# A change to a kernel

A Trainium2 kernel in raw Bass. Each change is traced through the code before it is run; then its result is given, and at the end why.

## The inputs

From the reference program:

~~~python
D_MODEL = 1024
BATCH = 1
SEQ = 4096
DEPTH = 1
CHUNK = 64
HEAD_DIM = 64
A_Q_HEADS = 8
A_KV_HEADS = 2
A_GROUP = A_Q_HEADS // A_KV_HEADS
A_WINDOW = 128
A_BACK_CHUNKS = A_WINDOW // CHUNK - 1
A_WIDTH = A_Q_HEADS * HEAD_DIM
A_KV_WIDTH = A_KV_HEADS * HEAD_DIM
B_HEADS = 8
B_BACK_CHUNKS = 8
B_MAX_REL = 128
B_WIDTH = B_HEADS * HEAD_DIM
N_BRANCHES = 2
ROT_DIM = HEAD_DIM // 4
ROPE_THETA = 500000.0
EPS = 1e-5
NEG_INF = -1e30
IN_SPLITS = [A_WIDTH, A_KV_WIDTH, A_KV_WIDTH, A_WIDTH,
             B_WIDTH, B_WIDTH, B_WIDTH, B_WIDTH,
             D_MODEL, D_MODEL]
IN_TOTAL = int(sum(IN_SPLITS))
kernel_name = "hybrid_swa_sink_chunked_relpos_block"
_drawn_inputs = setup_inputs
def setup_inputs(seed: int = 0) -> dict:
    key = jax.random.key(seed)
    ks = jax.random.split(key, 12)
    f32 = jnp.float32
    x = jax.random.normal(ks[0], (BATCH, SEQ, D_MODEL), f32)
    norm_g = 1.0 + 0.02 * jax.random.normal(ks[1], (DEPTH, D_MODEL), f32)
    w_in = jax.random.normal(ks[2], (DEPTH, D_MODEL, IN_TOTAL), f32) * D_MODEL ** -0.5
    a_sinks = 0.5 * jax.random.normal(ks[3], (DEPTH, A_Q_HEADS), f32)
    b_rel_bias = 0.1 * jax.random.normal(ks[4], (DEPTH, B_HEADS, 2 * B_MAX_REL + 1), f32)
    w_br_a = jax.random.normal(ks[5], (DEPTH, A_WIDTH, D_MODEL), f32) * A_WIDTH ** -0.5
    w_br_b = jax.random.normal(ks[6], (DEPTH, B_WIDTH, D_MODEL), f32) * B_WIDTH ** -0.5
    gate_bias = 0.02 * jax.random.normal(ks[7], (DEPTH, N_BRANCHES, D_MODEL), f32)
    w_out = jax.random.normal(ks[8], (DEPTH, D_MODEL, D_MODEL), f32) * D_MODEL ** -0.5
    final_g = 1.0 + 0.02 * jax.random.normal(ks[9], (D_MODEL,), f32)
    return {"x": x, "norm_g": norm_g, "w_in": w_in, "a_sinks": a_sinks,
            "b_rel_bias": b_rel_bias, "w_br_a": w_br_a, "w_br_b": w_br_b,
            "gate_bias": gate_bias, "w_out": w_out, "final_g": final_g}
def setup_inputs(seed=0):
    import zlib
    import numpy as np
    out = dict(_drawn_inputs(seed))
    spreads = {}
    factors = {'norm_g': 8.0, 'a_sinks': 8.0, 'b_rel_bias': 8.0, 'gate_bias': 8.0, 'final_g': 2.85}
    for name, (base, spread) in spreads.items():
        noise = np.random.default_rng([zlib.crc32(name.encode()), seed]).standard_normal(out[name].shape)
        drawn = base * np.exp(spread * noise) if base else spread * noise
        out[name] = __import__('jax').numpy.asarray(drawn.astype(out[name].dtype))
    for name, factor in factors.items():
        out[name] = (out[name] * factor).astype(out[name].dtype)
    return out
~~~

## The kernel

This version passes the check below. Parts that the changes do not touch are left out, as marked.

~~~python
import concourse.bass as bass
from concourse import mybir
import numpy as np
FP32 = mybir.dt.float32
FP32R = mybir.dt.float32r
BF16 = mybir.dt.bfloat16
ALU = mybir.AluOpType
ACT = mybir.ActivationFunctionType
AX = mybir.AxisListType
P = 128
D = 1024
KT = D // P
SEQ = 4096
BLK = 512
TT = BLK // P
NBLK = SEQ // BLK
HD = 64
HALF_ROT = HD // 8
PAIRS = 4
SETS = 2 * PAIRS
CHUNK = 64
A_KEYS = 2 * P
B_KEYS = 5 * P
B_HALF = B_KEYS // 2
BACK = B_KEYS // P - 1
NEG = -1e30
EPS = 1e-5
SCALE = HD ** -0.5
ORDER = [4, 0, 5, 1, 6, 2, 7, 3]
POS = {s: n for n, s in enumerate(ORDER)}
A_TURNS = [[(0, 0), (1, 0)], [(0, 1), (1, 1)], [(0, 2), (1, 2)], [(0, 3), (1, 3), (0, -1), (1, -1)]]
B_TURNS = [[(0, -3), (1, -3)], [(0, -2)], [(1, -2)], [(0, -1)], [(1, -1)], [(0, 0)], [(1, 0)], [(0, 1)],
           [(1, 1)], [(0, 2), (1, 2)], [(0, -4), (1, -4), (0, 3), (1, 3)]]
A_BURSTS = [[0], [1], [2], [3, -1]]
B_BURSTS = [[-1], [-3], [-2], [0], [1], [2], [-4, 3]]
A_OUT = (0, 1, 1, 0)
B_OUT = (1, 0, 0, 1, 0, 1, 0, 0, 0, 1, 1)
RING = 6
FOLD = 32
def turns_of(s):
    return A_TURNS if s < PAIRS else B_TURNS
def bursts_of(s):
    return A_BURSTS if s < PAIRS else B_BURSTS
def queries_of(s, j):
    back = 1 if s < PAIRS else BACK
    t0, t1 = max(j, 0), min(TT - 1, j + back)
    return t0, t1 - t0 + 1
def segments(s, u, first):
    out, col = [], 0
    for hh, j in turns_of(s)[u]:
        if first and j < 0:
            continue
        t0, n = queries_of(s, j)
        out.append((hh, j, t0, n, col))
        col += n * P
    assert col <= BLK
    return out
def weight_tiles():
    names = ("k4 q4 k0 q0 v0 z4 k5 q5 z0 q1 k6 z5 q6 k7 q2 z1 z6 q7 z2 ga0 q3 z7 gb0 z3 "
             "ga1 gb1 ga2 gb2")
    tiles = [("vt", kk) for kk in range(O_TILES)] + [(t[:-1], int(t[-1])) for t in names.split()]
    for d in range(KT):
        tiles.append(("br", d))
        if d + AHEAD < KT:
            tiles += [("ga", d + AHEAD), ("gb", d + AHEAD)]
    return tiles + [("o", e) for e in range(KT)]
AHEAD = 3
HALVES = 2
O_TILES = KT // HALVES
V_BANK = 1
Z_TH = 2 * AHEAD - 1
SQUARED_AT = (4, 5, 8, 10)
SPREAD_AT = 12
BROADCAST_AT = 17
NORMED_AT = 18
G_OUT_AT = 24
TILES = weight_tiles()
NW = len(TILES)
assert NW % 2 == 0 and len(set(TILES)) == NW
O_BANKED = 2
A_BEATS = "T0 X2 F G F T1 X3 F H D T2 S0 V0 V1 F E0 T3 F C F S1 V2 V3 F E1 F F S2 L F E2 F F S3 N"
B_BEATS = "F X3 G F T0 F H D T1 F T2 F T3 C F T4 F T5 S0 S1 V0 V1 V2 F T6 E0 F T7 E1 L F T8 F T9 F T10 N S2 S3 V3 V4 V5 V6"
LAST_BEATS = "T0 X2 F G F T1 X3 F H D T2 V0 V1 F T3 F C L V2 V3 F F N F F F F F"
BEATS_QUARTERS = 12
EARLY = 2
FIRST_SCORES = (9, 12, 15, 18)
ROW_PARTS = 4
SPLIT_AT = (3, 1)
KEPT = range(PAIRS - 1, SETS)
QUARTERS = 4
def block_plan():
    plan = []
    def tile(name, n):
        i = TILES.index((name, n))
        return [[("mm", i, c)] for c in range(QUARTERS - 1)] + [[("mm", i, QUARTERS - 1), ("job", name, n)]]
    def tiles(first, last):
        return [g for t in TILES[TILES.index(first):TILES.index(last) + 1] for g in tile(*t)]
    q4, k, q, v = tile("q", 4), tile("k", 0), tile("q", 0), tile("v", 0)
    lead = [[("mm", n, c)] for n in range(O_TILES) for c in range(QUARTERS)]
    lead[0] = [("claim_v",), *lead[0]]
    lead[-1] = [*lead[-1], ("v_out",)]
    lead += [*tile("k", 4), *q4, *k, [*q[0], ("rope_in_k", 0)], q[1], q[2], [("rope_k", 0), *q[3]],
             [*v[0], ("rope_in", 0)], v[1], v[2], [("rope", 0), *v[3]]]
    for t in range(TT):
        at_ = QUARTERS * O_TILES + FIRST_SCORES[t]
        lead[at_] = [("scores", ORDER[0], t), *lead[at_]]
        lead[at_ + 1] = [*lead[at_ + 1], ("exps", ORDER[0], t)]
    lead[-1] = [*lead[-1], ("keep_k", ORDER[0])]
    for t in range(TT):
        lead[2 * t + 1] = [*lead[2 * t + 1], ("square", t)]
        lead[2 * t + 7] = [*lead[2 * t + 7], ("finish", t)]
        lead[2 * t + 11] = [*lead[2 * t + 11], ("store", t)]
    for steps in lead:
        plan += steps
    fill = tiles(("z", ORDER[0]), ("gb", AHEAD - 1))
    first_fill = TILES.index(("z", ORDER[0]))
    fill[1] = [("turn_v", 0), *fill[1]]
    for i in range(first_fill, TILES.index(("gb", AHEAD - 1)) + 1):
        name, s = TILES[i]
        at_ = QUARTERS * (i - first_fill + 1)
        if name == "q" and s < PAIRS:
            fill[at_] = [*fill[at_], ("rope_in", s)]
            fill[at_ + 3] = [("rope", s), *fill[at_ + 3]]
    fill += [[("mm", TILES.index(("br", 0)), 0)], [("mm", TILES.index(("br", 0)), 1), ("job", "ya", 0)]]
    for n, s in enumerate(ORDER):
        nxt = ORDER[n + 1] if n + 1 < SETS else None
        quarters = 0
        for beat in (LAST_BEATS if nxt is None else A_BEATS if s < PAIRS else B_BEATS).split():
            kind, no = beat[0], int(beat[1:] or 0)
            if kind == "F":
                quarters += 1
                steps = fill.pop(0) if fill else []
                plan += steps
            elif kind == "T":
                plan.append(("turn_p", s, no))
            elif kind == "V":
                plan.append(("values", s, no))
            elif kind == "S" and nxt is not None:
                plan.append(("scores", nxt, no))
            elif kind == "E" and nxt is not None:
                plan.append(("exps", nxt, no))
                if no == TT - 1 and nxt in KEPT:
                    plan.append(("keep_k", nxt))
            elif kind == "X" and (s < PAIRS or n):
                plan.append(("exps", s, no))
                if no == TT - 1 and s in KEPT:
                    plan.append(("keep_k", s))
            elif kind == "D":
                plan += [("sink", s), ("denominators", s)]
            elif kind in "CLN":
                plan.append(({"C": "den_store", "L": "den_load", "N": "norm"}[kind], s))
            elif kind == "G" and n:
                plan.append(("gate", ORDER[n - 1]))
            elif kind == "H" and n:
                plan.append(("gate_rest", ORDER[n - 1]))
                if ORDER[n - 1] in KEPT:
                    plan.append(("keep_v", ORDER[n - 1]))
        assert quarters == BEATS_QUARTERS and ("norm", s) in plan
    for steps in fill:
        plan += steps
    plan += [("gate", ORDER[-1]), ("gate_rest", ORDER[-1])]
    early = tile("ga", AHEAD)[:EARLY]
    for steps in early:
# ... lines 164 to 221 left out
PLAN = block_plan()
def check_plan():
    assert [step[1] for step in PLAN if step[:1] == ("mm",) and step[2] == 0] == list(range(NW))
USES_ACC = ("job", "turn_v")
check_plan()
def numbered(steps, kinds):
    return {step: n for n, step in enumerate(s for s in steps if s[0] in kinds)}
BRANCH = (("job", "ya"), ("job", "yb"))
JOB = numbered([s for s in PLAN if s[:2] not in BRANCH], USES_ACC)
NJOB = len(JOB)
# ... lines 232 to 254 left out
WHERE, ON_BANK = accumulators()
ROPE_NO = numbered(PLAN, ("rope_k", "rope"))
NROPE = PAIRS + 1
KEEP_NO = numbered(PLAN, ("keep_k", "keep_v"))
NKEEP = len(KEEP_NO)
NUNIT = 2 * SETS * TT
NTILE = SETS * TT
def turn_table(first):
    no, on = {}, [0, 0]
    for step in PLAN:
        if step[0] == "turn_p" and segments(step[1], step[2], first):
            engine = (A_OUT if step[1] < PAIRS else B_OUT)[step[2]]
            on[engine] += 1
            no[step[1:]] = (len(no), engine, on[engine])
    return no, on
FIRST_TURN, FIRST_ON = turn_table(True)
TURN, TURN_ON = turn_table(False)
def turns_for(s, v, first):
    table = FIRST_TURN if first else TURN
    return [(s, u) for u in range(len(turns_of(s)))
            if (s, u) in table and any(j in bursts_of(s)[v] for _, j, *_ in segments(s, u, first))]
def check_ring():
    for first, table in ((True, FIRST_TURN), (False, TURN)):
        done, at_ = {}, {}
        for i, step in enumerate(PLAN):
            if step[0] == "values":
                for turn in turns_for(step[1], step[2], first):
                    done[turn] = i
            elif step[0] == "turn_p":
                at_[step[1:]] = i
        order = list(table)
        for k, turn in enumerate(order):
            assert k < RING or done[order[k - RING]] < at_[turn], (first, turn)
check_ring()
def program(nc, x, x_t, w, near, far, sinks, norm_g, final_g, gate_b, rope_tab, eye, den_rows, out):
    off = [(nc.sbuf_base + 63) // 64 * 64]
    def at(name, shape, dt, offset):
        return nc.alloc_sbuf_tensor_at(name, shape, dt, offset=offset)
    def sb(name, shape, dt=FP32):
        size = int(np.prod(shape[1:])) * (2 if dt == BF16 else 4)
        here = off[0]
        off[0] += (size + 63) // 64 * 64
        return at(name, shape, dt, here)
# ... lines 298 to 324 left out
    pa_at = pt_at + 4 * BLK * 4
    assert pa_at + 4 * TT * A_KEYS <= m_at + 8 * 4 * KT * BLK
    y_lo_at = y_at + 4 * SETS * BLK
    pre = [at(f"pre{i}", [P, BLK], FP32, y_lo_at + 4 * BLK * n) for i, n in enumerate((3, 2))]
    bias = sb("bias", [P, 9, A_KEYS])
    x_in0_at = off[0]
    x_in = [sb("x_in0", [P, D]), at("x_in1", [P, D], FP32, q_at)]
    probs_a = [at("probs_a0", [P, TT, A_KEYS], FP32, pa_at), at("probs_a1", [P, TT, A_KEYS], FP32, x_in0_at)]
    g_in = sb("g_in", [P, KT])
    cs = sb("cs", [P, 2, BLK])
# ... lines 335 to 362 left out
    acc = [nc.alloc_psum_tensor(f"acc{i}", [P, BLK], FP32) for i in range(2)]
    sc = [nc.alloc_psum_tensor(f"sc{i}", [P, 2, BLK], FP32) for i in range(2)]
    ps_pt = nc.alloc_psum_tensor("ps_pt", [P, BLK], FP32)
    ps_o = nc.alloc_psum_tensor("ps_o", [P, BLK], FP32)
    ps_rstd = ps_pt
    ps_y = (sc[1][:, 0, :], sc[1][:, 1, :])
    ps_tok = ((ps_pt[:, :], ps_o[:, :], sc[0][:, 0, :], sc[0][:, 1, :]),
              (acc[0][:, :], acc[1][:, :], sc[1][:, 0, :], sc[1][:, 1, :]))
    ps_v = (sc[0][:, 0, :], sc[0][:, 1, :], ps_o[:, :], acc[V_BANK][:, :])
    sem = nc.alloc_semaphore
    consts_in = sem("consts_in")
# ... lines 374 to 382 left out
    y_full = sem("y_full")
    ya_read = sem("ya_read")
    yb_read = sem("yb_read")
    x_spread = sem("x_spread")
    rstd_turned = sem("rstd_turned")
    xt_in = [sem(f"xt_in{i}") for i in range(2)]
    h_done = sem("h_done")
    o_used = sem("o_used")
    v_used = sem("v_used")
    v_out = [sem("v_out_act"), sem("v_out_dve")]
    o_full = sem("o_full")
    rows_added = sem("rows_added")
    scores_full = sem("scores_full")
    scores_shaped = sem("scores_shaped")
    max_ready = sem("max_ready")
    neg_ready = sem("neg_ready")
    probs_ready = sem("probs_ready")
    pt_full = sem("pt_full")
    pt_out = [sem("pt_out_act"), sem("pt_out_dve")]
    pair_valued = sem("pair_valued")
    rope_swapped = [sem(f"rope_swapped{i}") for i in range(2)]
    rope_cos = sem("rope_cos")
    rope_sin = sem("rope_sin")
    rot_zeroed = sem("rot_zeroed")
    rope_done = sem("rope_done")
    cs_in = sem("cs_in")
    z_tanh = sem("z_tanh")
    sink_exp = sem("sink_exp")
    den_ready = sem("den_ready")
    rden_ready = sem("rden_ready")
    rden_turned = sem("rden_turned")
    den_sent = sem("den_sent")
    den_in = sem("den_in")
    normed = sem("normed")
    y_whole = sem("y_whole")
    y_hi_done = sem("y_hi_done")
    y_done = sem("y_done")
    m_whole = sem("m_whole")
    m_hi_done = sem("m_hi_done")
    m_done = sem("m_done")
    kept = sem("kept")
    x_came = [sem(f"x_came{i}") for i in range(2)]
    x_ssq = sem("x_ssq")
    x_var = sem("x_var")
    x_rstd = sem("x_rstd")
    x_normed = sem("x_normed")
    h_hi_done = sem("h_hi_done")
    rows_in = [sem(f"rows_in{i}") for i in range(ROW_PARTS)]
    o_ssq = sem("o_ssq")
    o_var = sem("o_var")
    o_rstd = sem("o_rstd")
    o_done = sem("o_done")
    g_came = sem("g_came")
    out_sent = sem("out_sent")
    pool_waited = sem("pool_waited")
    zeroed = sem("zeroed")
    c_dve = sem("c_dve")
    N_CONSTS = 4
    ADDED = HALVES * TT - O_BANKED
    def x_tile(b, t):
        return rows[:, t, :] if isinstance(b, int) and b == 0 else x_in[t % 2][:, :]
    def xt_part(i):
        return slice(i * (KT // 2), (i + 1) * (KT // 2))
    def half_tile(half):
        return slice(half * (KT // 2) * P, (half + 1) * (KT // 2) * P)
    def wait_full(eng, b, step):
        eng.wait_ge(acc_full, b * NJOB + (JOB[step] + 1))
    def wait_freed(eng, b, step):
        bank_, k = WHERE[step]
        eng.wait_ge(acc_free[bank_], b * ON_BANK[bank_] + (k + 1))
    def bank(step):
        return acc[WHERE[step][0]]
    def free(step):
        return acc_free[WHERE[step][0]]
    def tile_no(b, s, t):
        return b * NTILE + (POS[s] * TT + t)
    def unit(b, s, t, hh):
        return b * NUNIT + (POS[s] * 2 * TT + 2 * t + hh)
    def score_tile(s, hh, t):
        if s < PAIRS:
            return sc[hh][:, t % 2, 0:A_KEYS]
        return sc[hh][:, :, 0:B_HALF]
    def weights_of(s, hh, t):
        return (probs_a if s < PAIRS else probs_b)[hh][:, t, :]
    def head_no(s, hh):
        return s + PAIRS * hh if s < PAIRS else 2 * (s - PAIRS) + hh
    def a_begin(first, t):
        return P if first and t == 0 else CHUNK
    def wait_tile_loaded(eng, b, n):
        eng.wait_ge(w_in[n % 2], 16 * (b * (NW // 2) + (n // 2 + 1)))
    def early_half(n):
        name, idx = TILES[n]
        return name != "br" and not (name == "o" and idx % O_TILES == O_TILES - 1)
    NEARLY = sum(early_half(n) for n in range(NW))
    def wait_tile_used(eng, b, n, half):
        if n < 0:
            b, n = b - 1, n + NW
        name, idx = TILES[n]
        if name == "br":
            eng.wait_ge(y_full, b * (2 * KT) + (2 * idx + half + 1))
        elif half == 0 and early_half(n):
            eng.wait_ge(w_half_used, b * NEARLY + (sum(early_half(i) for i in range(n)) + 1))
        elif name == "vt":
            eng.wait_ge(v_used, b * O_TILES + (idx + 1))
        elif name == "o":
            part_, kk = divmod(idx, O_TILES)
            if kk == O_TILES - 1:
                eng.wait_ge(o_full, b * (HALVES * TT) + TT * (part_ + 1))
            else:
                eng.wait_ge(o_used, b * (KT - HALVES) + (part_ * (O_TILES - 1) + kk + 1))
        else:
            wait_full(eng, b, ("job", name, idx))
    def wait_rows(eng, b):
        eng.wait_ge(rows_added, (b + 1) * ADDED)
        for t in range(O_BANKED):
            wait_freed(eng, b, ("claim_o", t))
    def turned_by(b, turn):
        if isinstance(b, int) and b == 0:
            return FIRST_TURN[turn][0] + 1
        return b * len(TURN) + (TURN[turn][0] + 1 + len(FIRST_TURN) - len(TURN))
    def turn_wait(eng, b, turn):
        if isinstance(b, int) and b == 0:
            _, engine, n = FIRST_TURN[turn]
            eng.wait_ge(pt_out[engine], n)
        else:
            _, engine, n = TURN[turn]
            eng.wait_ge(pt_out[engine], b * TURN_ON[engine] + (n + FIRST_ON[engine] - TURN_ON[engine]))
    def ring(first, turn):
        return probs_t[(FIRST_TURN if first else TURN)[turn][0] % RING]
    def wait_kept(eng, b, kind, s):
        eng.wait_ge(kept, (b - 1) * NKEEP + (KEEP_NO[(kind, s)] + 1))
    def blocks(eng, body):
        body(0, True, False)
        with eng.Fori(1, NBLK - 1) as b:
            body(b, False, False)
        body(NBLK - 1, False, True)
    blk = nc.Block()
    with blk as block:
        @block.sync
        def _(sp):
            def load_w(b, n):
                if n >= NW:
                    b, n = b + 1, n - NW
                g = b * NW + n
                if not (isinstance(b, int) and g < 2):
                    sp.wait_ge(w_split, 2 * g - 2)
                sp.dma_start(w_raw[n % 2][:, :], w[n]).then_inc(w_in[n % 2], 16)
            def load_x(b, t):
                sp.dma_start(x_in[t % 2][:, :], x[bass.ds(b * BLK + t * P, P), :]).then_inc(x_came[t % 2], 16)
            def load_xt(b, i):
                sp.dma_start(xt[:, xt_part(i), :],
                             x_t[bass.ds(b, 1), :, xt_part(i), :].rearrange("a p k t -> (a p) k t")).then_inc(xt_in[i], 16)
            def load_rows(b, part_):
                c = slice(part_ * (D // ROW_PARTS), (part_ + 1) * (D // ROW_PARTS))
                sp.dma_start(rows[:, :, c],
                             x[bass.ds(b * BLK, BLK), c].rearrange("(t p) d -> p t d", p=P)).then_inc(rows_in[part_], 16)
            def swap(b, step):
                i = ROPE_NO[("rope_k" if step[1] == "k" else "rope", step[2])] % 2
                wait_freed(sp, b, step)
                for h0 in (0, HD):
                    for to, src in ((h0, h0 + HALF_ROT), (h0 + HALF_ROT, h0)):
                        sp.dma_start(rot[i][to:to + HALF_ROT, :], pre[i][src:src + HALF_ROT, :]).then_inc(rope_swapped[i], 16)
            def den_store(b, s):
                sp.wait_ge(rden_turned, b * SETS + (POS[s] + 1))
                for i in range(P // FOLD):
                    sp.dma_start(den_rows[:, i, :], rden_t[i * FOLD:i * FOLD + 2 * TT, :]).then_inc(den_sent, 16)
            def den_load(b, s):
                sp.wait_ge(den_sent, (b * SETS + (POS[s] + 1)) * (16 * (P // FOLD)))
                for hh in range(2):
                    src = den_rows[hh * TT:(hh + 1) * TT].rearrange("t i c -> (t i c)")
                    sp.dma_start(part[HD * hh:HD * hh + HD, :],
                                 src.unsqueeze(0).to_broadcast([HD, BLK])).then_inc(den_in, 16)
            def store(b, t):
                sp.wait_ge(o_done, b * TT + (t + 1))
                sp.dma_start(out[bass.ds(b * BLK + t * P, P), :], rows[:, t, :]).then_inc(out_sent, 16)
# ... lines 558 to 611 left out
        def _(pool):
            def hold(semaphore, count):
                pool.wait_ge(semaphore, count)
                pool.sem_inc(pool_waited, 1)
# ... lines 616 to 623 left out
            def rsqrt(which, t, n, got, got_count, mid, done, count):
                hold(got, got_count)
                pool.tensor_scalar(var[:, which, t:t + n], ssq[:, which, t:t + n], 1.0 / D, EPS,
                                   ALU.mult, ALU.add).then_inc(mid, 1)
                hold(mid, count)
                pool.tensor_tensor(rstd[:, which, t:t + n], var[:, which, t:t + n], mhalf[:, 0:n],
                                   ALU.pow).then_inc(done, 1)
            def rsqrt_x(b):
                rsqrt(0, 0, TT, x_ssq, (b + 1) * TT, x_var, x_rstd, b + 1)
            def rsqrt_row(b, t):
                rsqrt(1, t, 1, o_ssq, b * TT + (t + 1), o_var, o_rstd, b * TT + (t + 1))
            def split_lo(b, n, half):
                if n >= NW:
                    b, n = b + 1, n - NW
                c = half_tile(half)
                pool.wait_ge(w_hi_done, b * (2 * NW) + (2 * n + half + 1))
                pool.tensor_tensor(w_lo[n % 2][:, c], w_raw[n % 2][:, c], w_hi[n % 2][:, c].bitcast(FP32),
                                   ALU.subtract).then_inc(w_split, 1)
            def roped(step):
                return k_a[:, P:P + BLK] if step[0].endswith("_k") else q[POS[step[1]] % 2][:, :]
# ... lines 644 to 646 left out
            def body(b, first, last):
                for step in PLAN:
# ... lines 649 to 655 left out
                    elif step[0] == "keep_k" and not last:
                        s = step[1]
                        hold(scores_full, tile_no(b, s, TT - 1) + 1)
                        if s < PAIRS:
                            pool.tensor_copy(k_a[:, 0:P], k_a[:, BLK:BLK + P]).then_inc(kept, 1)
# ... lines 661 to 694 left out
        def _(pe):
            pe.wait_ge(ident_in, 16)
            def claim(b, step):
                bank_, k = WHERE[step]
                if not (isinstance(b, int) and b == 0 and k == 0):
                    pe.wait_ge(acc_free[bank_], b * ON_BANK[bank_] + k)
            def wait_both(b, *jobs):
                early, late = sorted(jobs, key=lambda j: WHERE[j][1])
                wait_freed(pe, b, late)
                if WHERE[early][0] != WHERE[late][0]:
                    wait_freed(pe, b, early)
            def claim_with(b, step, source):
                claim(b, step)
                if WHERE[source][0] != WHERE[step][0]:
                    wait_freed(pe, b, source)
            def turn_rstd(b):
                pe.wait_ge(x_spread, b + 1)
                if not (isinstance(b, int) and b == 0):
                    pe.wait_ge(rows_added, (b - 1) * ADDED + 1)
                for t in range(TT):
                    mm = pe.transpose(ps_rstd[:, t * P:(t + 1) * P], spread[:, t, :], ident[:, :])
                mm.then_inc(rstd_turned, 1)
# ... lines 717 to 723 left out
                    if half == 0:
                        pe.wait_ge(m_done, b * KT + (KT if closing else 2 * kk + c // 2 + 1))
                if half and kk == 0 and c == 0:
                    pe.wait_ge(ya_read, b * KT + KT)
                    pe.wait_ge(yb_read, b * KT + KT)
                if closing:
                    todo = [(c, j) for j in range(2)]
                else:
                    todo = [(2 * (c % 2) + i, c // 2) for i in range(2)]
                for t, j in todo:
                    k = 2 * kk + j
                    dst = ps_tok[half][t]
                    m_h, m_l = m_hi[:, k, t * P:(t + 1) * P], m_lo[:, k, t * P:(t + 1) * P]
                    hi = w_hi[n % 2][:, j * BLK:(j + 1) * BLK]
                    lo = w_lo[n % 2][:, j * BLK:(j + 1) * BLK]
                    pe.matmul(dst, m_h, hi, start=k == 0, stop=False)
                    pe.matmul(dst, m_h, lo, start=False, stop=False)
                    mm = pe.matmul(dst, m_l, hi, start=False, stop=k == KT - 1)
                if closing:
                    mm.then_inc(o_full, 1)
                elif c == 1:
                    mm.then_inc(w_half_used, 1)
                elif c == QUARTERS - 1:
                    mm.then_inc(o_used, 1)
            def value_columns(b, first, n, c):
                kk = TILES[n][1]
                if c % 2 == 0:
                    pe.wait_ge(w_split, b * (2 * NW) + (2 * n + c // 2 + 1))
                    pe.wait_ge(h_done, b * KT + (2 * kk + c // 2 + 1))
                if n == 0 and c == 0 and not first:
                    pe.wait_ge(rows_added, (b - 1) * ADDED + TT)
                j = c // 2
                k = 2 * kk + j
                for t in (2 * (c % 2), 2 * (c % 2) + 1):
                    dst = ps_v[t]
                    h_h, h_l = h_hi[:, k, t * P:(t + 1) * P], h_lo[:, k, t * P:(t + 1) * P]
                    hi = w_hi[n % 2][:, j * BLK:(j + 1) * BLK]
                    lo = w_lo[n % 2][:, j * BLK:(j + 1) * BLK]
                    pe.matmul(dst, h_h, hi, start=k == 0, stop=False)
                    pe.matmul(dst, h_h, lo, start=False, stop=False)
                    mm = pe.matmul(dst, h_l, hi, start=False, stop=k == KT - 1)
                if c == 1:
                    mm.then_inc(w_half_used, 1)
                elif c == QUARTERS - 1:
                    mm.then_inc(v_used, 1)
            def products(b, first, n, c):
                name, idx = TILES[n]
                if name == "vt":
                    value_columns(b, first, n, c)
                    return
                if name == "o":
                    token_products(b, n, c)
                    return
                branch = name == "br"
                if branch and c % 2 == 0 and not (first and idx == 0):
                    pe.wait_ge((ya_read, yb_read)[c // 2], b * KT + idx)
                elif c == 0 and not branch:
                    claim(b, ("job", name, idx))
                if c % 2 == 0:
                    pe.wait_ge(w_split, b * (2 * NW) + (2 * n + c // 2 + 1))
                if branch and idx == 0 and c % 2 == 0:
                    pe.wait_ge(y_done, b * SETS + (POS[SETS - 1] + 1, SETS)[c // 2])
                src_hi, src_lo = (y_hi, y_lo) if branch else (h_hi, h_lo)
                dst = ps_y[c // 2] if branch else bank(("job", name, idx))
                for k in (2 * c, 2 * c + 1):
                    hi = w_hi[n % 2][:, k * P:(k + 1) * P]
                    lo = w_lo[n % 2][:, k * P:(k + 1) * P]
                    begin = k == 0 or branch and k == 4
                    end = k == KT - 1 or branch and k == 3
                    row = (k + PAIRS) % SETS if branch else k
                    pe.matmul(dst[:, :], hi, src_hi[:, row, :], start=begin, stop=False)
                    pe.matmul(dst[:, :], hi, src_lo[:, row, :], start=False, stop=False)
                    mm = pe.matmul(dst[:, :], lo, src_hi[:, row, :], start=False, stop=end)
                if end:
                    mm.then_inc(y_full if branch else acc_full, 1)
                elif c == 1:
                    mm.then_inc(w_half_used, 1)
            def scores(b, first, s, t):
                n = POS[s]
                a_branch = s < PAIRS
                free_from = n * 2 * TT + (2 * (t - 1) if a_branch and t >= 2 else 0 if a_branch else 2 * t)
                if not (first and free_from == 0):
                    pe.wait_ge(probs_ready, b * NUNIT + free_from)
                if n == 0 and t == 0:
                    for engine in range(2):
                        pe.wait_ge(v_out[engine], (2 - engine) * b + (2 - engine))
                if n == 0 and t == 0 and not first:
                    wait_rows(pe, b - 1)
                    pe.wait_ge(ya_read, b * KT)
                    pe.wait_ge(yb_read, b * KT)
                if t == 0:
                    if a_branch:
                        pe.wait_ge(rope_done, b * NROPE + (s + 2))
                        if not first:
                            wait_kept(pe, b, "keep_k", PAIRS - 1)
                    else:
                        wait_both(b, ("job", "k", s), ("job", "q", s))
                        if not first:
                            wait_kept(pe, b, "keep_k", s)
                if a_branch:
                    c = a_begin(first, t)
                    for hh in range(2):
                        rows_ = slice(HD * hh, HD * hh + HD)
                        mm = pe.matmul(score_tile(s, hh, t)[:, c:A_KEYS], q[n % 2][rows_, t * P:(t + 1) * P],
                                       k_a[rows_, t * P + c:t * P + A_KEYS], start=True, stop=True)
                else:
                    gone = (BACK - t) * P if first else 0
                    for c in range(2):
                        lo = max(gone - c * B_HALF, 0)
                        for hh in range(2):
                            rows_ = slice(HD * hh, HD * hh + HD)
                            if lo < B_HALF:
                                mm = pe.matmul(sc[hh][:, c, lo:B_HALF], q[n % 2][rows_, t * P:(t + 1) * P],
                                               k_b[rows_, s - PAIRS, t * P + c * B_HALF + lo:t * P + (c + 1) * B_HALF],
                                               start=True, stop=True)
                mm.then_inc(scores_full, 1)
            def turn_p(b, first, s, u):
                parts = segments(s, u, first)
                if not parts:
                    return
                order = list(FIRST_TURN if first else TURN)
                k = order.index((s, u))
                needed = max(t0 + n for _, _, t0, n, _ in parts)
                pe.wait_ge(probs_ready, unit(b, s, needed - 1, 1) + 1)
                if k:
                    turn_wait(pe, b, order[k - 1])
                back = 1 if s < PAIRS else BACK
                for hh, j, t0, n, col in parts:
                    for t in range(t0, t0 + n):
                        r = j - t + back
                        mm = pe.transpose(ps_pt[:, col + (t - t0) * P:col + (t - t0 + 1) * P],
                                          weights_of(s, hh, t)[:, r * P:(r + 1) * P], ident[:, :])
                mm.then_inc(pt_full, 1)
            def values(b, first, s, v):
                js = [j for j in bursts_of(s)[v] if not (first and j < 0)]
                if not js:
                    return
                every = [j for burst in bursts_of(s) for j in burst if not (first and j < 0)]
                if js[0] == every[0]:
                    if s < PAIRS:
                        wait_freed(pe, b, ("turn_v", 0))
                    else:
                        for engine in range(2):
                            pe.wait_ge(v_out[engine], (2 - engine) * b + (2 - engine))
                    if not first:
                        wait_kept(pe, b, "keep_v", max(s, PAIRS - 1))
                    if not (first and POS[s] == 0):
                        pe.wait_ge(y_whole, b * SETS + POS[s])
                for turn in turns_for(s, v, first):
                    turn_wait(pe, b, turn)
                for j in js:
                    for hh in range(2):
                        turn, n, t0, col = next((turn, n, t0, col) for turn in turns_for(s, v, first)
                                                for h, key, t0, n, col in segments(*turn, first) if (h, key) == (hh, j))
                        if s < PAIRS:
                            val = v_a[:, 1 + j, HD * hh:HD * hh + HD]
                        else:
                            c = (s - PAIRS) * P + HD * hh
                            val = v_b[:, TT + j, c:c + HD]
                        mm = pe.matmul(ps_o[HD * hh:HD * hh + HD, t0 * P:(t0 + n) * P], val,
                                       ring(first, turn)[:, col:col + n * P],
# ... lines 885 to 887 left out
            def turn_four(b, step, src):
                for c in range(4):
                    mm = pe.transpose(bank(step)[:, c * P:(c + 1) * P], src[:, c * P:(c + 1) * P], ident[:, :])
                mm.then_inc(acc_full, 1)
# ... lines 892 to 911 left out
        def _(act):
            def split_hi(b, n, half):
                if n >= NW:
                    b, n = b + 1, n - NW
                c = half_tile(half)
                wait_tile_loaded(act, b, n)
                if not (isinstance(b, int) and b == 0 and n < 2):
                    wait_tile_used(act, b, n - 2, half)
                act.activation(w_hi[n % 2][:, c], w_raw[n % 2][:, c], ACT.Copy).then_inc(w_hi_done, 1)
            def square_x(b, t):
                if isinstance(b, int) and b == 0:
                    act.wait_ge(first_x_in[t], 16)
                else:
                    act.wait_ge(x_came[t % 2], 16 * ((b - 1) * (TT // 2) + (t // 2 + 1)))
                if t:
                    act.wait_ge(x_ssq, b * TT + t)
                act.activation(junk[:, :], x_tile(b, t), ACT.Square,
                               accum_out=ssq[:, 0, t:t + 1]).then_inc(x_ssq, 1)
            def square_row(b, t):
                if t == 0:
                    wait_rows(act, b)
                else:
                    act.wait_ge(o_ssq, b * TT + t)
                act.activation(junk[:, :], rows[:, t, :], ACT.Square,
                               accum_out=ssq[:, 1, t:t + 1]).then_inc(o_ssq, 1)
            def h_part(b, k):
                act.wait_ge(x_normed, b * KT + (k + 1))
                act.activation(h_hi[:, k, :], xt[:, k, :], ACT.Copy).then_inc(h_hi_done, 1)
# ... lines 940 to 974 left out
            def body(b, first, last):
                for step in PLAN:
# ... lines 977 to 993 left out
                    elif kind == "exps":
                        s, t = step[1:]
                        for hh in range(2):
                            c = 2 * t + hh
                            act.wait_ge(neg_ready, unit(b, s, t, hh) + 1)
                            p_ = weights_of(s, hh, t)
                            if s >= PAIRS:
                                p_ = p_.rearrange("p (c k) -> p c k", c=2)
                            act.activation(p_, score_tile(s, hh, t), ACT.Exp, bias=negm[:, POS[s] % 2, c:c + 1],
                                           accum_out=sums[:, POS[s] % 2, c:c + 1]).then_inc(probs_ready, 1)
                    elif kind == "turn_p":
                        turn, parts = step[1:], segments(*step[1:], first)
                        if parts and TURN[turn][1] == 0:
                            n = sum(part_[3] for part_ in parts) * P
                            act.wait_ge(pt_full, turned_by(b, turn))
                            act.activation(ring(first, turn)[:, 0:n], ps_pt[:, 0:n], ACT.Copy).then_inc(pt_out[0], 1)
                    elif kind == "sink" and step[1] < PAIRS:
                        s = step[1]
                        nm = negm[:, POS[s] % 2, :].rearrange("p (t h) -> p h t", h=2)
                        es = esink[:, :].rearrange("p (t h) -> p h t", h=2)
                        for hh in range(2):
                            head = head_no(s, hh)
                            act.activation(es[:, hh, :], nm[:, hh, :], ACT.Exp,
                                           bias=sink_sb[:, head:head + 1]).then_inc(sink_exp, 1)
                    elif kind == "gate":
                        s = step[1]
                        act.wait_ge(y_whole, b * SETS + (POS[s] + 1))
                        if s == ORDER[0] and not first:
                            act.wait_ge(out_sent, b * (16 * TT))
                        act.activation(y_hi[:, s, :], whole[:, :], ACT.Copy).then_inc(y_hi_done, 1)
                    elif kind == "next_square" and not last:
                        square_x(b + 1, step[1])
                    elif kind == "next_h" and not last:
                        h_part(b + 1, step[1])
                    elif kind == "square" and not first:
                        square_row(b - 1, step[1])
            blocks(act, body)
            for t in range(TT):
                square_row(NBLK - 1, t)
        @block.vector
        def _(dve):
            def spread_rstd(b):
                dve.wait_ge(x_rstd, b + 1)
                if not (isinstance(b, int) and b == 0):
                    dve.wait_ge(m_done, b * KT)
                dve.tensor_scalar(spread[:, :, :], rstd[:, 0, :].unsqueeze(2).to_broadcast([P, TT, P]), 1.0, None,
                                  ALU.mult).then_inc(x_spread, 1)
            def norm_x(b, k):
                if k == 0:
                    dve.wait_ge(rstd_turned, b + 1)
                if k % (KT // 2) == 0:
                    dve.wait_ge(xt_in[k // (KT // 2)], 16 * (b + 1))
                dve.scalar_tensor_tensor(out=xt[:, k, :], in0=xt[:, k, :], scalar=g_in[:, k:k + 1],
                                         in1=ps_rstd[:, :], op0=ALU.mult, op1=ALU.mult).then_inc(x_normed, 1)
            def h_rest(b, k):
                dve.wait_ge(h_hi_done, b * KT + (k + 1))
                dve.tensor_tensor(h_lo[:, k, :], xt[:, k, :], h_hi[:, k, :].bitcast(FP32),
                                  ALU.subtract).then_inc(h_done, 1)
            def next_h(b, k):
                norm_x(b, k)
                if k:
                    h_rest(b, k - 1)
                if k == KT - 1:
                    h_rest(b, k)
            def finish(b, t):
                dve.wait_ge(o_rstd, b * TT + (t + 1))
                if t == 0:
                    dve.wait_ge(g_came, 16 * (b + 1))
                dve.scalar_tensor_tensor(out=rows[:, t, :], in0=rows[:, t, :], scalar=rstd[:, 1, t:t + 1],
                                         in1=g_out[:, :], op0=ALU.mult, op1=ALU.mult).then_inc(o_done, 1)
            spread_rstd(0)
            dve.wait_ge(norm_in, 16)
            for k in range(KT):
                next_h(0, k)
            dve.wait_ge(consts_in, 16 * N_CONSTS)
            dve.tensor_scalar(gb_half[:, :], gb_raw[:, :], 0.5, None, ALU.mult).then_inc(c_dve, 1)
            for h in range(8):
                dve.tensor_scalar(bias[:, h, :], bias[:, h, :], far_sb[:, h:h + 1], None,
                                  ALU.subtract).then_inc(c_dve, 1)
            dve.memset(bias[:, 8, :], 0.0).then_inc(c_dve, 1)
            dve.wait_ge(c_dve, 10)
            dve.memset(bias[0:CHUNK, :, A_KEYS - CHUNK:A_KEYS], NEG).then_inc(c_dve, 1)
            dve.memset(bias[CHUNK:P, 8, CHUNK:P], NEG).then_inc(c_dve, 1)
            dve.wait_ge(c_dve, 12)
            def shape_scores(b, first, s, t, hh):
                s_ = sc[hh]
                if hh == 0:
                    dve.wait_ge(scores_full, tile_no(b, s, t) + 1)
                if s < PAIRS:
                    c = a_begin(first, t)
                    dve.memset(score_tile(s, hh, t)[:, 0:c], NEG)
                    tab, dst = bias[:, 8, c:A_KEYS], score_tile(s, hh, t)[:, c:A_KEYS]
                else:
                    c = P if first and t == 0 else 0
                    if first:
                        gone = (BACK - t) * P
                        dve.memset(s_[:, 0, 0:min(gone, B_HALF)], NEG)
                        if gone > B_HALF:
                            dve.memset(s_[:, 1, 0:gone - B_HALF], NEG)
                    else:
                        dve.memset(s_[CHUNK:P, 0, 0:CHUNK], NEG)
                    near0 = B_KEYS - A_KEYS - B_HALF
                    tab, dst = bias[:, head_no(s, hh), c:A_KEYS], s_[:, 1, near0 + c:B_HALF]
                dve.tensor_tensor(dst, dst, tab, ALU.add).then_inc(scores_shaped, 1)
            def row_max(b, s, t, hh):
                n, c = POS[s], 2 * t + hh
                nm = negm[:, n % 2, c:c + 1]
                dve.wait_ge(scores_shaped, unit(b, s, t, hh) + 1)
                if s >= PAIRS:
                    dve.tensor_reduce(nm, score_tile(s, hh, t), AX.XY, ALU.max, negate=True).then_inc(neg_ready, 1)
                    return
                head = head_no(s, hh)
                dve.tensor_reduce(mx[:, hh:hh + 1], score_tile(s, hh, t)[:, CHUNK:A_KEYS], AX.X, ALU.max).then_inc(max_ready, 1)
                dve.wait_ge(max_ready, b * (NUNIT // 2) + (n // 2 * 2 * TT + c + 1))
                dve.tensor_scalar(nm, mx[:, hh:hh + 1], sink_sb[:, head:head + 1], -1.0,
                                  ALU.max, ALU.mult).then_inc(neg_ready, 1)
            def job_done(b, first, step):
                name, idx = step[1:]
                if name == "z":
                    n = POS[idx]
                    dve.wait_ge(z_tanh, b * SETS + (n + 1))
                    if n >= 2:
                        dve.wait_ge(normed, b * SETS + (n - 1))
                    elif n == 1 and not first:
                        dve.wait_ge(o_ssq, b * TT)
                    elif not first:
                        dve.wait_ge(m_whole, b * KT)
                    dve.scalar_tensor_tensor(out=z[n % 2][:, :], in0=th[:, Z_TH, :], scalar=1.0,
                                             in1=bank(step)[:, :],
                                             op0=ALU.add, op1=ALU.mult).then_inc(free(step), 1)
                elif name in ("ya", "yb"):
                    i = ("ya", "yb").index(name)
                    wait_freed(dve, b, ("job", ("ga", "gb")[i], idx))
                    dve.wait_ge(y_full, b * (2 * KT) + (2 * idx + i + 1))
                    dst = (z[0], gate)[i]
                    dve.scalar_tensor_tensor(out=dst[:, :], in0=th[:, 2 * (idx % AHEAD) + i, :], scalar=1.0,
                                             in1=ps_y[i],
                                             op0=ALU.add, op1=ALU.mult).then_inc((ya_read, yb_read)[i], 1)
                    if i:
                        dve.wait_ge(ya_read, b * KT + (idx + 1))
                        dve.wait_ge(yb_read, b * KT + (idx + 1))
                        dve.tensor_tensor(whole[:, :], z[0][:, :], gate[:, :], ALU.add).then_inc(m_whole, 1)
            def body(b, first, last):
                for step in PLAN:
                    kind = step[0]
                    if kind == "job":
                        job_done(b, first, step)
                    elif kind == "scores":
                        for hh in range(2):
                            shape_scores(b, first, *step[1:], hh)
                            row_max(b, *step[1:], hh)
                    elif kind == "turn_p":
                        turn, parts = step[1:], segments(*step[1:], first)
                        if parts and TURN[turn][1] == 1:
                            n = sum(part_[3] for part_ in parts) * P
                            dve.wait_ge(pt_full, turned_by(b, turn))
                            dve.tensor_copy(ring(first, turn)[:, 0:n], ps_pt[:, 0:n]).then_inc(pt_out[1], 1)
                    elif kind == "turn_v":
                        wait_full(dve, b, step)
                        if not first:
                            wait_kept(dve, b, "keep_v", PAIRS - 1)
                        dve.tensor_copy(v_a[:, 1:1 + TT, :],
                                        bank(step)[:, :].rearrange("p (t c) -> p t c", t=TT)).then_inc(free(step), 1)
                    elif kind == "v_out":
                        dve.wait_ge(v_used, (b + 1) * O_TILES)
                        if not first:
                            wait_kept(dve, b, "keep_v", SETS - 1)
                        dve.tensor_copy(v_b[:, TT + 3, :], ps_v[3]).then_inc(free(("claim_v",)), 1)
                        dve.tensor_copy(v_b[:, TT + 1, :], ps_v[1]).then_inc(v_out[1], 1)
                    elif kind == "denominators":
                        s = step[1]
                        n = POS[s]
                        dve.wait_ge(probs_ready, unit(b, s, TT - 1, 1) + 1)
                        total = sums[:, n % 2, :]
                        if s < PAIRS:
# ... lines 1169 to 1238 left out
def kernel(x, norm_g, w_in, a_sinks, b_rel_bias, w_br_a, w_br_b, gate_bias, w_out, final_g):
# ... lines 1240 to 1246 left out
    def columns(name, n):
        if name in ("ga", "gb"):
            return starts[name] + n * P + np.arange(P)
        if n >= PAIRS:
            return starts[name + "b"] + (n - PAIRS) * P + np.arange(P)
        if name in ("k", "v"):
            return starts[name + "a"] + np.arange(P)
        return starts[name + "a"] + a_ch[n * P:(n + 1) * P]
# ... lines 1255 to 1271 left out
    w = np.ascontiguousarray(np.stack(tiles))
    dist = P + np.arange(P)[:, None] - np.arange(A_KEYS)[None, :]
    near = np.ascontiguousarray(b_rel_bias[0][:, np.clip(dist, -P, P) + P].transpose(1, 0, 2))
    far = np.ascontiguousarray(np.broadcast_to(b_rel_bias[0][:, 2 * P], (P, 8)))
# ... lines 1276 to 1286 left out
    args = {n: nc.dram_tensor(n, a.shape, mybir.dt.from_np(a.dtype), kind="ExternalInput").ap()
            for n, a in arrays.items()}
    args["den_rows"] = nc.dram_tensor("den_rows", (2 * TT, P // FOLD, FOLD), FP32, kind="Internal").ap()
    args["out"] = nc.dram_tensor("out", (SEQ, D), FP32, kind="ExternalOutput").ap()
# ... lines 1291 to 1294 left out
~~~

## The check

Each version is built for the chip and then run in the instruction-level simulator with its race detector on. The run must end, and the outputs must be finite and agree with the reference within bounds. A version can fail by a data race, a semaphore race, a deadlock, NaN or inf, wrong values, a read of memory that it has not written, or a refusal by the build. The simulator fills memory that was never written with NaN and refuses most reads of bytes that still belong to an earlier tile.

## Change 1, to the kernel above

~~~diff
--- before.py
+++ after.py
@@ -34,7 +34,7 @@
 A_BURSTS = [[0], [1], [2], [3, -1]]
 B_BURSTS = [[-1], [-3], [-2], [0], [1], [2], [-4, 3]]
 A_OUT = (0, 1, 1, 0)
-B_OUT = (1, 0, 0, 1, 0, 1, 0, 0, 0, 1, 1)
+B_OUT = (1, 0, 0, 1, 1, 0, 0, 0, 0, 0, 1)
 RING = 6
 FOLD = 32
 def turns_of(s):
@@ -78,9 +78,9 @@
 NW = len(TILES)
 assert NW % 2 == 0 and len(set(TILES)) == NW
 O_BANKED = 2
-A_BEATS = "T0 X2 F G F T1 X3 F H D T2 S0 V0 V1 F E0 T3 F C F S1 V2 V3 F E1 F F S2 L F E2 F F S3 N"
-B_BEATS = "F X3 G F T0 F H D T1 F T2 F T3 C F T4 F T5 S0 S1 V0 V1 V2 F T6 E0 F T7 E1 L F T8 F T9 F T10 N S2 S3 V3 V4 V5 V6"
-LAST_BEATS = "T0 X2 F G F T1 X3 F H D T2 V0 V1 F T3 F C L V2 V3 F F N F F F F F"
+A_BEATS = "T0 F G T1 F H D T2 S0 V0 V1 F E0 T3 F F C S1 V2 V3 F E1 F F S2 F L E2 F F S3 F E3 N"
+B_BEATS = "F T0 F G T1 F H D T2 F T3 F C T4 F T5 S0 S1 S2 S3 V0 V1 V2 F T6 E0 F T7 E1 F L T8 E2 F T9 E3 F T10 F N V3 V4 V5 V6"
+LAST_BEATS = "T0 F G T1 F H D T2 V0 V1 F T3 F F C L V2 V3 F F N F F F F F"
 BEATS_QUARTERS = 12
 EARLY = 2
 FIRST_SCORES = (9, 12, 15, 18)
@@ -460,7 +460,7 @@
         return b * NUNIT + (POS[s] * 2 * TT + 2 * t + hh)
     def score_tile(s, hh, t):
         if s < PAIRS:
-            return sc[hh][:, t % 2, 0:A_KEYS]
+            return sc[hh][:, t % 2, t // 2 * A_KEYS:(t // 2 + 1) * A_KEYS]
         return sc[hh][:, :, 0:B_HALF]
     def weights_of(s, hh, t):
         return (probs_a if s < PAIRS else probs_b)[hh][:, t, :]
@@ -801,7 +801,7 @@
             def scores(b, first, s, t):
                 n = POS[s]
                 a_branch = s < PAIRS
-                free_from = n * 2 * TT + (2 * (t - 1) if a_branch and t >= 2 else 0 if a_branch else 2 * t)
+                free_from = n * 2 * TT + (0 if a_branch else 2 * t)
                 if not (first and free_from == 0):
                     pe.wait_ge(probs_ready, b * NUNIT + free_from)
                 if n == 0 and t == 0:
~~~

### Trace

1. Hunks in order.
 - `B_OUT`: the engine that evacuates B turns 4, 5, 7 and 9 changes; this touches `ps_pt`, `probs_t`, `pt_out`.
 - Beat strings: the X beats go, E2 and E3 appear, and S0 to S3 stand together in `B_BEATS`; this touches the order of `scores`, `exps`, `keep_k`.
 - `score_tile` for A: tile t moves to bank t % 2, columns 256·(t // 2) onward.
 - `scores`: the A wait for t >= 2 drops to `free_from = n * 2 * TT`; this touches `probs_ready`.

2. `B_OUT`: new tuple (1,0,0,1,1,0,0,0,0,0,1), eleven entries for eleven turns. ACT and DVE both pick engines from the table and `turn_wait` uses the same table, so `pt_out` counts are recomputed for each. Each turn after a block's first still waits on its predecessor's evacuation through `turn_wait(pe, b, order[k - 1])`, so among a block's turns the one `ps_pt` bank has one owner at a time. ACT Copy and `tensor_copy` both read PSUM legally. Closed.

3. Do the beats still count twelve quarters? A: two F before H, then 3, 4-5, 6, 7-8, 9, 10-11, 12: twelve. B: F1 before T0, F7 after V2, F9 before L, F12 before N: twelve. LAST: seven before N, five after: twelve. The assertion holds, and N appears in each.

4. Does the ring of six still drain? T and V keep their relative order in every string. In B, T6 needs T0's slot, valued by V1 (j = -3); T10 needs T4, valued by V0 (j = -1). Both precede T6. `check_ring` closes this.

5. Are all exps still issued? ORDER[0] = 4 gets them in `lead`. Every later set gets E0 to E3 from its predecessor's string, and `keep_k` follows at E3 for sets in KEPT. Set 3 follows set 7, a B set, so its E3 exists. Each appears once.

6. Can the new order deadlock? In A_BEATS the next B set goes S0 E0 S1 E1 S2 E2 S3 E3; B scores at t wait for 2·t probs, each already issued on ACT earlier. In B_BEATS, ACT has T6, E0, T7, E1, T8, E2, T9, E3. E0 needs `neg_ready` from DVE's S0, which needs `scores_full` from PE's S0, placed before T6. No cycle appears.

7. Do early A exps overwrite live `probs_a`? During a B set the turns read `probs_b`; the previous A set's turns end in its own beats before that. E0 and E1 were already placed there. The extra two write other t rows of the same tensor. `negm` and `sums` alternate by POS % 2. Closed.

8. Geometry: `sc[hh]` is [P, 2, 512] fp32, one 2 KiB bank per middle index. A_KEYS = 256, so t = 0 takes bank 0 columns 0-255, t = 2 bank 0 columns 256-511; t = 1 and 3 share bank 1 likewise. In bounds, and bytes are disjoint. Each matmul has start and stop on its own, so a cleared has_written bit harms no open sum: clearing leaves data, as the Trainium skill's PSUM page states.

9. Does anything order PE's t = 2 write against DVE and ACT on t = 0? Set 0 has POS 1, so n = 1; `free_from` = 8 for every t. In block 0 PE waits `probs_ready >= 8`, the last set's exps, once satisfied for all four tiles. The t = 0 extra waits concern rope and kept keys. So PE issues t = 0, 1, 2, 3 with no wait on tile 0's consumers. The earlier formula gave 8 + 2 = 10 at t = 2, exactly both exps of t = 0.

10. On DVE, `scores_full` for tile 0 lets `dve.memset(score_tile(...)[:, 0:c], NEG)`, the `tensor_tensor` add and `tensor_reduce` run on sc[0] and sc[1], bank 0. PE then writes columns 256-511 of those same banks, all 128 partitions. Later ACT's Exp of tile 0 reads bank 0 while DVE shapes tile 2 there: `neg_ready` orders tile 0's exp after its own maximum, not against tile 2's shaping. The PSUM page of the Trainium skill says two different engines on one bank and quadrant collide even at disjoint columns, and that hardware does not arbitrate. The same holds for t = 1 and 3.

11. Could queue order help? PE, DVE and ACT are separate engines, and only semaphores connect them; the sole PE wait is already met. The conflict stands, and repeats for sets 0 to 3 in every block.

12. Parts of `accumulators`, `block_plan`, `body`, `values` and `token_products` are left out; none of the printed waits depends on them for step 9. The counts, ring and exps close. What remains is the unordered sharing of score banks between PE, DVE and ACT, met at the first A set. The forecast is a PSUM bank conflict reported as a data race; the doubt is whether disjoint columns are judged by bank.

Verdict before the run: it fails with a data race (chance of passing: 17 in 100).

### Result

The version failed with a data race.

~~~text
PsumBankConflict: PSUM bank conflict (core 0): DVE WRITE(sc0) and the earlier PE WRITE(sc0) both use PSUM bank 2, partitions 0-31, and nothing orders them: the earlier instruction is PE instruction #281 and engine DVE is only synchronized with PE instructions through #278.
Prior Instruction I-3004 :  PE Matmult wait:S[probs_ready]>=8 out=[dt.float32@sc0_set+320:[[1024, 128], [1, 192]]] in=[dt.float32@k_a_59_set+320:[[640, 64], [1, 192]], dt.float32@q1_62_set+256:[[512, 64], [1, 128]]] start_tensor_calc=True stop_tensor_calc=True tile_size=(64, 128) tile_position=(0, 0) 
Current Instruction I-12717 : DVE Memset wait:S[scores_full]>=5 out=[dt.float32@sc0_set:[[1024, 128], [1, 128]]] mode=Const constant=4048155338 
~~~

## Trying a fix

Steps 9 and 10 found it: wait 8 is set 0's unchanged `free_from`, `scores_full` 5 its tile 0, +320 tile 2's column 256+64. Tile 2 must wait for 10, but then S2, printed before T6 and E0, would deadlock; so S2 and S3 must follow E0 and E1.

~~~diff
--- before.py
+++ after.py
@@ -80,5 +80,5 @@
 O_BANKED = 2
 A_BEATS = "T0 F G T1 F H D T2 S0 V0 V1 F E0 T3 F F C S1 V2 V3 F E1 F F S2 F L E2 F F S3 F E3 N"
-B_BEATS = "F T0 F G T1 F H D T2 F T3 F C T4 F T5 S0 S1 S2 S3 V0 V1 V2 F T6 E0 F T7 E1 F L T8 E2 F T9 E3 F T10 F N V3 V4 V5 V6"
+B_BEATS = "F T0 F G T1 F H D T2 F T3 F C T4 F T5 S0 S1 V0 V1 V2 F T6 E0 F T7 E1 F L T8 F T9 F T10 F N S2 S3 V3 V4 V5 V6 E2 E3"
 LAST_BEATS = "T0 F G T1 F H D T2 V0 V1 F T3 F F C L V2 V3 F F N F F F F F"
 BEATS_QUARTERS = 12
@@ -802,5 +802,5 @@
                 n = POS[s]
                 a_branch = s < PAIRS
-                free_from = n * 2 * TT + (0 if a_branch else 2 * t)
+                free_from = n * 2 * TT + (2 * (t - 1) if a_branch and t >= 2 else 0 if a_branch else 2 * t)
                 if not (first and free_from == 0):
                     pe.wait_ge(probs_ready, b * NUNIT + free_from)
~~~

Tiles 2 and 3 now wait for both exps of tiles 0 and 1, which orders PE, DVE and ACT on each shared bank. E0 and E1 precede S2 and S3, so that wait can be met, and twelve F beats remain. E2 and E3 still come once, before the next T0. The risk is a left-out user of `C`, `L` or `N`, or a second fault from the moved turns and gates. Chance of passing: 76 in 100.

The patched version passed the check.

The run confirms the restored wait with its new beat order, in the simulator and not on a chip. It cures the fault: each bank's second A tile follows the first one's exps. It gives up PE's early issue and S0 to S3 together. "Tile 2 must wait for 10" is too strong: `shape_scores` could instead hold DVE for the last A tile's scores and the earlier tile's exps. Whether that alternative meets a cycle rests partly on left-out lines. Neither edit of the patch ran alone.

## Why change 1 failed

By the Trainium skill's PSUM page, two engines on one bank and quadrant must be ordered, disjoint columns included. Before the change, PE's wait for the exps of tile t - 2 kept each later A tile behind DVE and ACT on its bank.

By the same page a chip would raise `PSUM_COLLISION`, mostly losing a colliding DVE write, whenever the accesses overlap in time.

The trace in hindsight. Steps 8 to 10 decided it: the geometry, one wait value for every t, and DVE's shaping against PE's later write.

Step 10 says "PE then writes columns 256-511"; tile 2 writes 320-511, since `a_begin` gives 64 for t = 2. Step 1 says that the engine changes for B turns 4, 5, 7 and 9; the two `B_OUT` tuples differ at 4, 5 and 9 only, and turn 7 stays on ACT, which does not touch the verdict.

The second conflict in step 10, ACT's Exp of tile 0 against DVE's shaping of tile 2, was not reported by a run; the patched version lacks it, because PE's write of tile 2 waits for that Exp and DVE's shaping waits for the write.

The result settles the doubt in step 12: disjoint columns are judged by bank. Step 6 found no cycle for the loosened wait; with the wait restored, change 1's place of S2 in `B_BEATS` would have made one, and the patched version's order ran to its end.

To carry over. When tiles in one PSUM bank are given disjoint columns and a wait between their users is loosened, check by bank and 32-partition quadrant, not by column, that waits still order every two of PE, DVE and ACT that touch it.
